# A change to a kernel

A Trainium2 kernel in raw Bass. Each change is traced through the code before it is run; then its result is given, and at the end why.

## The inputs

From the reference program:

~~~python
D_MODEL = 1024
BATCH = 1
SEQ = 512
DEPTH = 1
HEAD_DIM = 64
ROPE_THETA = 10000.0
RMS_EPS = 1e-6
NEG_INF = -1e30
Q_BLOCK = 64
A_HEADS = 8
IDX_HEADS = 8
IDX_DIM = 32
DSA_TOPK_MAX = 256
B_HEADS = 8
B_KV_HEADS = 2
B_GROUP = B_HEADS // B_KV_HEADS
CMP_LEN = 32
CMP_STRIDE = 16
CMP_HIDDEN = 128
SLC_LEN = 64
SLC_TOPN = 16
WINDOW = 512
N_GROUPS = 4
EXPERTS_PER_GROUP = 8
N_EXPERTS = N_GROUPS * EXPERTS_PER_GROUP
TOP_K_INNER = 2
D_EXPERT = 256
MOE_BLOCK = 256
IN_SPLITS = (A_HEADS * HEAD_DIM, HEAD_DIM, HEAD_DIM, IDX_HEADS * IDX_DIM, IDX_DIM, IDX_HEADS,
             B_HEADS * HEAD_DIM, 6 * B_KV_HEADS * HEAD_DIM, 3 * B_HEADS, D_MODEL, D_MODEL)
IN_WIDTH = sum(IN_SPLITS)
SPLIT_POINTS = tuple(int(v) for v in np.cumsum(IN_SPLITS)[:-1])
DEPTH_2 = 2
MIX_WIDTH = D_MODEL
ATT_WIDTH = MIX_WIDTH // 2
FOURIER_WIDTH = MIX_WIDTH - ATT_WIDTH
N_HEADS = 8
HEAD_DIM_2 = ATT_WIDTH // (2 * N_HEADS)
V_HEAD_DIM = 2 * HEAD_DIM_2
N_FGROUPS = 4
Q_BLOCK_2 = 128
def setup_inputs(seed=0):
    out = dict(first_inputs(seed))
    for name, value in second_inputs(seed + 1).items():
        if name != "x":
            out[name + "_2"] = value
    return out
def setup_inputs(seed=0):
    import zlib
    import numpy as np
    out = dict(_drawn_inputs(seed))
    spreads = {}
    factors = {'pe_k': 8.0,
     'b_group': 8.0,
     'b_expert': 8.0,
     'norm_final': 2.699,
     'ln_in_g_2': 5.126,
     'ln_in_b_2': 3.022,
     'subln_g_2': 38.45,
     'b_f_2': 34.529,
     'ln1_g_2': 3.953,
     'ln1_b_2': 3.587,
     'ln2_g_2': 3.871,
     'ln2_b_2': 10.131}
    for name, (base, spread) in spreads.items():
        noise = np.random.default_rng([zlib.crc32(name.encode()), seed]).standard_normal(out[name].shape)
        drawn = base * np.exp(spread * noise) if base else spread * noise
        out[name] = jnp.asarray(drawn.astype(out[name].dtype))
    for name, factor in factors.items():
        out[name] = (out[name] * factor).astype(out[name].dtype)
    return out
~~~

## The kernel

This version passes the check below. Parts that the changes do not touch are left out, as marked.

~~~python
from contextlib import ExitStack
import math
import numpy as np
import concourse.bass as bass
from concourse import mybir
F32 = mybir.dt.float32
F32R = mybir.dt.float32r
I32 = mybir.dt.int32
U32 = mybir.dt.uint32
ALU = mybir.AluOpType
ACT = mybir.ActivationFunctionType
AX = mybir.AxisListType.X
# ... lines 13 to 120 left out
    place, before, last, r = [], [], {}, 0
# ... lines 122 to 132 left out
def build_program(nc, io):
    with ExitStack() as ctx:
# ... lines 135 to 404 left out
        def hi_to(e, n):
            while halved["hi"] < n:
                i = halved["hi"]
                halved["hi"] += 1
                if i in WHOLE:
                    continue
                cell, of, n_landed = RX[i]
                e.wait_ge(*at(f"w_raw{of}", n_landed))
                if HB[i] is not None:
                    e.wait_ge(*at("w_used", HB[i] + 1))
                e.activation(flat(whi[HX[i]], i), flat(raw[cell], i), ACT.Copy).then_inc(sem("w_hi"), 1)
        def lo_to(e, n):
            while halved["lo"] < n:
                i = halved["lo"]
                halved["lo"] += 1
                if i in WHOLE:
                    continue
                e.wait_ge(*at("w_hi", halved_by(i)))
                e.tensor_tensor(flat(wlo[HX[i]], i), flat(raw[RX[i][0]], i), fr(flat(whi[HX[i]], i)), ALU.subtract).then_inc(sem("w_lo"), 1)
        def chunk(e, i):
            e.wait_ge(*at("w_lo", halved_by(i)))
            return view(whi[HX[i]], i), view(wlo[HX[i]], i)
        def landed_chunk(e, i):
            cell, of, n_landed = RX[i]
            e.wait_ge(*at(f"w_raw{of}", n_landed))
            return view(raw[cell], i)
        def mm3(e, out, xh, xl, yh, yl, start, stop):
            e.matmul(out, xh, yh, start=start, stop=False, skip_group_check=True)
            e.matmul(out, xh, yl, start=False, stop=False, skip_group_check=True)
            return e.matmul(out, xl, yh, start=False, stop=stop, skip_group_check=True)
        def gemm_tail(e, name, units, xhi, xlo, banks, behind):
            w = []
            for t in range(NT):
                sl = slice(t * P, t * P + P)
                for n, (i, ks) in enumerate(units):
                    if t == 0:
                        w.append(chunk(e, i))
                    hi, lo = w[n]
                    for kk, k in enumerate(ks):
                        end = n == len(units) - 1 and kk == len(ks) - 1
                        m = mm3(e, bank[banks[t]][:, :], xhi[:, k, sl], xlo[:, k, sl], hi[:, kk, :], lo[:, kk, :], False, end)
                    if t == 3:
                        m.then_inc(sem("w_used"), 1)
                if t < 3:
                    m.then_inc(sem("mm_" + name), 1)
                behind(t)
        def gemm_tok(e, name, c0, xhi, xlo, kt, width, banks, free, after=None, tail=0, behind=None, head=0):
            for j in range(len(banks)):
                last = tail if j == len(banks) - 1 else 0
                for s in range(0 if j else head, kt // 2 - last):
                    i = c0 + j * (kt // 2) + s
                    hi, lo = chunk(e, i)
                    for kk in range(2):
                        k = 2 * s + kk
                        for t in range(NT):
                            if k == 0:
                                free(e, j, t)
                            sl = slice(t * P, t * P + P)
                            m = mm3(e, bank[banks[j][t]][:, 0:width], xhi[:, k, sl], xlo[:, k, sl], hi[:, kk, :], lo[:, kk, :], k == 0, k == kt - 1)
                            if k == kt - 1 and t < 3:
                                m.then_inc(sem("mm_" + name), 1)
                    m.then_inc(sem("w_used"), 1)
                    if after:
                        after(e, j * (kt // 2) + s)
                if last:
                    ss = range(kt // 2 - last, kt // 2)
                    gemm_tail(e, name, [(c0 + j * (kt // 2) + s, (2 * s, 2 * s + 1)) for s in ss], xhi, xlo, banks[j], behind)
        def tok_done(e, name, c0, kt, j, t):
            if t < 3:
                e.wait_ge(*at("mm_" + name, 3 * j + t + 1))
            else:
                e.wait_ge(*at("w_used", c0 + (j + 1) * (kt // 2)))
        def gemm_feat(e, name, c0, xhi, xlo, kt, bs, free, after=None):
            for s in range(kt // 4):
                hi, lo = chunk(e, c0 + s)
                for kk in range(4):
                    k = 4 * s + kk
                    for f in range(2):
                        if k == 0:
                            free(e, f)
                        sl = slice(f * P, f * P + P)
                        m = mm3(e, bank[bs[f]][:, :], hi[:, kk, sl], lo[:, kk, sl], xhi[:, k, :], xlo[:, k, :], k == 0, k == kt - 1)
                        if k == kt - 1 and f == 0:
                            m.then_inc(sem("mm_" + name), 1)
                m.then_inc(sem("w_used"), 1)
                if after:
                    after(e, s)
        def feat_halves(e, name, c0, xhi, xlo, bs, u, amid):
            w = [chunk(e, c0), chunk(e, c0 + 1)]
            for half in range(2):
                c = slice(256 * half, 256 * half + 256)
                e.wait_ge(*at("tr_lo", 8 * u + 4 * half + 4))
                for f, k in [(f, k) for f in range(2) for k in range(8)] if half == 0 else [(f, k) for k in range(8) for f in range(2)]:
                    hi, lo = w[k // 4]
                    sl = slice(f * P, f * P + P)
                    m = mm3(e, bank[bs[f]][:, c], hi[:, k % 4, sl], lo[:, k % 4, sl], xhi[:, k, c], xlo[:, k, c], k == 0, k == 7)
                    if half == 1 and k == 7 and f == 0:
                        m.then_inc(sem("mm_" + name), 1)
                    if half == 0 and k == 7:
                        amid(f)
            m.then_inc(sem("w_used"), 2)
        def turn_pe(e, u, t, src, banks):
            for g in range(2):
                b = banks[2 * (t % 2) + g]
                if t > 1:
                    e.wait_ge(*(at("tr_lo", 8 * u + 2 * (t - 2) + g + 1) if u < 2 else at("tr_v", 6 * (u - 2) + 2 * (t - 2) + g + 1)))
                for k in range(4):
                    m = e.transpose(bank[b][:, k * P:k * P + P], src[:, (4 * g + k) * P:(4 * g + k + 1) * P], ident)
                m.then_inc(sem("tr_pe"), 1)
        def turn_act(e, u, t, hi, banks):
            for g in range(2):
                pv = bank[banks[2 * (t % 2) + g]][:, :].rearrange("p (k n) -> p k n", k=4)
                e.wait_ge(*at("tr_pe", 8 * u + 2 * t + g + 1))
                e.activation(hi[:, 4 * g:4 * g + 4, t * P:t * P + P], pv, ACT.Copy).then_inc(sem("tr_hi"), 1)
        def turn_dve(e, u, t, hi, lo, banks):
            for g in range(2):
                pv = bank[banks[2 * (t % 2) + g]][:, :].rearrange("p (k n) -> p k n", k=4)
                h, l = hi[:, 4 * g:4 * g + 4, t * P:t * P + P], lo[:, 4 * g:4 * g + 4, t * P:t * P + P]
                e.wait_ge(*at("tr_hi", 8 * u + 2 * t + g + 1))
                e.tensor_tensor(l, pv, fr(h), ALU.subtract).then_inc(sem("tr_lo"), 1)
        def ev_free(e, n, t, g):
            e.wait_ge(*at("tr_pe", 8 * (n + 2) + 2 * t + g + 1))
            e.wait_ge(*at("tr_lo", 8 * (n + 2) + (2 * t - 1 + g if t else 0)))
        def gained_act(e, n, t, hi, banks):
            for g in range(2 if t < 2 else 1):
                ev_free(e, n, t, g)
                for k in range(4):
                    m = e.activation(EV[g][:, k * P:k * P + P], bank[banks[2 * (t % 2) + g]][:, k * P:k * P + P], ACT.Identity,
                                     bias=LNT[:, n, 1, 4 * g + k:4 * g + k + 1], scale=LNT[:, n, 0, 4 * g + k:4 * g + k + 1])
                m.then_inc(sem("tr_v"), 1)
            if t == 3:
                e.wait_ge(*at("tr_v", 6 * n + 6))
                e.activation(hi[:, 0:4, t * P:t * P + P], EV[0].rearrange("p (k n) -> p k n", k=4), ACT.Copy).then_inc(sem("tr_hi"), 1)
        def gained_pool(e, n, t, hi):
            e.wait_ge(*at("tr_v", 6 * n + (2 * t + 1 if t < 2 else 5)))
            e.tensor_copy(hi[:, 0:4, t * P:t * P + P], EV[0].rearrange("p (k n) -> p k n", k=4)).then_inc(sem("tr_hp"), 1)
        def gained_dve(e, n, t, banks):
            ev_free(e, n, t, 1)
            for k in range(4):
                m = e.tensor_scalar(EV[1][:, k * P:k * P + P], bank[banks[2 * (t % 2) + 1]][:, k * P:k * P + P], LNT[:, n, 0, 4 + k:5 + k], LNT[:, n, 1, 4 + k:5 + k],
                                    ALU.mult, ALU.add)
            m.then_inc(sem("tr_h1"), 1)
        def gained_hi(e, n, t, hi):
            e.wait_ge(*(at("tr_v", 6 * n + 2 * t + 2) if t < 2 else at("tr_h1", 6 * n + 2 * t - 1)))
            e.tensor_copy(hi[:, 4:8, t * P:t * P + P], EV[1].rearrange("p (k n) -> p k n", k=4)).then_inc(sem("tr_h1"), 1)
        def gained_lo(e, n, t, hi, lo):
            for g in ((0, 1) if t < 3 else (1, 0)):
                h, l = hi[:, 4 * g:4 * g + 4, t * P:t * P + P], lo[:, 4 * g:4 * g + 4, t * P:t * P + P]
                if g == 1:
                    e.wait_ge(*at("tr_h1", 6 * n + (t + 1 if t < 2 else 2 * t)))
                elif t < 3:
                    e.wait_ge(*at("tr_hp", 3 * n + t + 1))
                else:
                    e.wait_ge(*at("tr_hi", 16 + n + 1))
                e.tensor_tensor(l, EV[g].rearrange("p (k n) -> p k n", k=4), fr(h), ALU.subtract).then_inc(sem("tr_lo"), 1)
        def settle(e, n, t, g, b):
            e.wait_ge(*at("tr_pe", 8 * (n + 2) + 2 * t + 2))
            ln_gain(e, n, t, g)
            e.wait_ge(*at("ln_ga", 4 * n + t + 1))
            e.tensor_tensor(Hs[:, t, :], Hs[:, t, :], b, ALU.add).then_inc(sem("ln_ov"), 1)
        SQUARES = [0, 4, 12]
        def rms_square(e, u, t, x, st, scr):
            if u + t > 0:
                e.wait_ge(*at("rms_sq", SQUARES[u] + t))
            e.activation(scr, x[:, t, :], ACT.Square, accum_out=st[:, 8 + t:9 + t]).then_inc(sem("rms_sq"), 1)
        def rms_mean(e, u, t, st):
            e.wait_ge(*at("rms_sq", SQUARES[u] + t + 1))
            e.tensor_scalar(st[:, 4 + t:5 + t], st[:, 8 + t:9 + t], 1.0 / D, 1e-6, ALU.mult, ALU.add).then_inc(sem("rms_ms"), 1)
        def rms_root(e, u, t, st):
            e.wait_ge(*at("rms_ms", 4 * u + t + 1))
            e.tensor_tensor(st[:, t:t + 1], st[:, 4 + t:5 + t], eps[:, 0:1], ALU.pow).then_inc(sem("rms_rs"), 1)
        ln_bn = lnb[:, 0:48].rearrange("p (t s w) -> p t s w", t=4, s=2)
        ln_mv = lnb[:, 48:56].rearrange("p (t w) -> p t w", t=4)
        ln_r, ln_n = lnb[:, 56:60], lnb[:, 60:64]
        def ln_half(e, t, s):
            e.bn_stats(ln_bn[:, t, s, :], Hs[:, t, 512 * s:512 * s + 512]).then_inc(sem("ln_c"), 1)
        def ln_stats(e, u, t):
            n = 12 * u + 3 * t if u == 0 else 12 * u + 4 + 2 * t
            for s in ((0, 1) if u == 0 else (1,)):
                ln_half(e, t, s)
                n += 1
            e.wait_ge(*at("ln_c", n))
            e.bn_aggr(ln_mv[:, t, :], ln_bn[:, t, :, :].rearrange("p s w -> p (s w)")).then_inc(sem("ln_c"), 1)
            e.wait_ge(*at("ln_c", n + 1))
            e.tensor_scalar(ln_n[:, t:t + 1], ln_mv[:, t, 1:2], 1e-5, None, ALU.add).then_inc(sem("ln_st"), 1)
        def ln_root(e, u, t):
            e.wait_ge(*at("ln_st", 4 * u + t + 1))
            e.tensor_tensor(ln_r[:, t:t + 1], ln_n[:, t:t + 1], eps[:, 0:1], ALU.pow).then_inc(sem("ln_rs"), 1)
        def ln_shift(e, u, t):
            e.wait_ge(*at("ln_rs", 4 * u + t + 1))
            e.tensor_scalar(ln_n[:, t:t + 1], ln_mv[:, t, 0:1], ln_r[:, t:t + 1], -1.0, ALU.mult, ALU.mult).then_inc(sem("ln_nm"), 1)
        def ln_apply(e, u, t):
            e.wait_ge(*at("ln_nm", 4 * u + t + 1))
            e.activation(Hs[:, t, :], Hs[:, t, :], ACT.Identity, bias=ln_n[:, t:t + 1], scale=ln_r[:, t:t + 1]).then_inc(sem("ln_ap"), 1)
        def ln_gain(e, u, t, g):
            e.wait_ge(*at("ln_ap", 4 * u + t + 1))
            e.tensor_tensor(Hs[:, t, :], Hs[:, t, :], g, ALU.mult).then_inc(sem("ln_ga"), 1)
        def ln_offset_pool(e, u, t, b):
            e.wait_ge(*at("ln_ga", 4 * u + t + 1))
            e.tensor_tensor(Hs[:, t, 0:384], Hs[:, t, 0:384], b[:, 0:384], ALU.add).then_inc(sem("ln_og"), 1)
        def ln_offset_dve(e, u, t, b):
            e.wait_ge(*at("ln_ga", 4 * u + t + 1))
            e.tensor_tensor(Hs[:, t, 384:1024], Hs[:, t, 384:1024], b[:, 384:1024], ALU.add).then_inc(sem("ln_ov"), 1)
        def vector_layer_norm(e, n, before, hi, lo, chunk_to, banks):
            for t in range(NT):
                before(e, t)
                ln_stats(e, n, t)
                ln_shift(e, n, t)
                if t == 3:
                    gained_dve(e, n, 2, banks)
# ... lines 615 to 632 stand in the diff
                ln_root(e, n, t)
                if t > 0:
                    gained_pool(e, n, t - 1, hi)
        def turns(e, n, banks):
            def one(t):
                e.wait_ge(*at("ln_ap", 4 * n + t + 1))
                turn_pe(e, n + 2, t, Hs[:, t, :], banks)
            return (lambda t: one(t - 1) if t > 0 else None), (lambda f: one(3) if f == 0 else None)
        def doubled(e, slot, src, n, rep):
            d = DUP[slot][:, 0:4 * rep * n].rearrange("p (t r n) -> p t r n", t=4, r=rep)
            return e.tensor_scalar(d, src.unsqueeze(2).broadcast_to([P, 4, rep, n]), 1.0, 1.0, ALU.mult, ALU.mult)
        def dup_tile(slot, n, rep, t):
            return DUP[slot][:, 0:4 * rep * n].rearrange("p (t m) -> p t m", t=4)[:, t, :]
        def stack_lo(e, out, hi, b, nrow, mcol):
            return e.scalar_tensor_tensor(out=out[0:nrow, :], in0=fr(hi[0:nrow, :]), scalar=mneg[0:nrow, mcol:mcol + 1], in1=bank[b][0:nrow, :],
                                          op0=ALU.mult, op1=ALU.add)
        def gpsimd_constants(e):
            c = Chain(e, *at("const"))
            c.inc(e.memset(ident, 0.0))
            c.wait()
            c.inc(e.affine_select(out=ident, in_=ident, compare_op=ALU.not_equal, fill=1.0, base=0, pattern=[[-1, P]], channel_multiplier=1))
            c.inc(e.memset(zeros, 0.0))
            c.inc(e.memset(mneg, 0.0))
            for p0, p1, col in ((64, 128, 0), (32, 64, 1), (64, 96, 2)):
                c.wait()
                c.inc(e.memset(mneg[p0:p1, col:col + 1], -1.0))
            c.wait()
            c.inc(e.memset(eps[:, 0:1], -0.5))
        xv = io["x"].rearrange("(t p) n -> p t n", p=P)
        B03 = (0, 1, 2, 3)
        B47 = (4, 5, 6, 7)
        HEAD = 3
        def sync_norm1(e):
            for t in (0, 2):
                e.dma_start(X[:, t, :], xv[:, t, :]).then_inc(sem(f"x{t}"), 16)
        def scalar_norm1(e):
            e.dma_start(g1, io["norm_mix"].partition_broadcast(P)).then_inc(sem("g1"), 16)
            for t in (1, 3):
                e.dma_start(X[:, t, :], xv[:, t, :]).then_inc(sem(f"x{t}"), 16)
            e.dma_start(ti[:, 0:4], io["c_pos"]).then_inc(sem("pos"), 16)
            e.dma_start(invf, io["c_invf"]).then_inc(sem("invf"), 16)
            for t in range(NT):
                e.wait_ge(*at(f"x{t}", 16))
                rms_square(e, 0, t, X, st1, scr1)
            for t in range(NT):
                turn_act(e, 0, t, HThi, B47)
                hi_to(e, HEAD)
        def vector_norm1(e):
            def scaled(t):
                e.wait_ge(*at("rms_rs", t + 1))
                e.scalar_tensor_tensor(out=XN1[t], in0=X[:, t, :], scalar=st1[:, t:t + 1], in1=g1,
                                       op0=ALU.mult, op1=ALU.mult).then_inc(sem("n1_xn"), 1)
            rms_mean(e, 0, 0, st1)
            e.wait_ge(*at("g1", 16))
            scaled(0)
            rms_mean(e, 0, 1, st1)
            rms_mean(e, 0, 2, st1)
            scaled(1)
            rms_mean(e, 0, 3, st1)
            for t in range(NT):
                turn_dve(e, 0, t, HThi, HTlo, B47)
                if t == 0:
                    lo_to(e, HEAD)
                if t < 2:
                    scaled(t + 2)
        def gpsimd_norm1(e):
            e.wait_ge(*at("const", 8))
            for t in range(NT):
                rms_root(e, 0, t, st1)
        def tensor_norm1(e):
            e.wait_ge(*at("const", 8))
            w = []
            def first_products(t):
                e.wait_ge(*at("tr_lo", 2 * t + 2))
                sl = slice(t * P, t * P + P)
                for s in range(HEAD):
                    if t == 0:
                        w.append(chunk(e, CH["proj"] + s))
                    hi, lo = w[s]
                    for kk in range(2):
# ... lines 713 to 737 left out
        def rope(e, c, x, nh, half, cs, sn, tm):
            n = 4 * nh * half
            tmp = [tm[:, i, 0:n].rearrange("p (t h d) -> p t h d", t=4, h=nh) for i in range(4)]
            xv_ = x.rearrange("p t (h two d) -> p t h two d", h=nh, two=2)
            cb = cs.unsqueeze(2).broadcast_to([P, 4, nh, half])
            sb = sn.unsqueeze(2).broadcast_to([P, 4, nh, half])
# ... lines 744 to 1030 left out
        def scalar_proj(e):
            for u in range(20):
                hi_to(e, u + HL)
# ... lines 1034 to 1050 left out
            for u in range(16):
                hi_to(e, min(c0 + u + HL, c0 + 16))
# ... lines 1053 to 1080 left out
        def vector_proj(e):
# ... lines 1082 to 1107 left out
            for u in range(20):
                lo_to(e, u + HL)
# ... lines 1110 to 1124 left out
            for u in range(16):
                lo_to(e, min(c0 + u + HL, c0 + 16))
# ... lines 1127 to 1263 left out
        def scalar_attention(e):
            for i in range(NB + 5):
# ... lines 1266 to 1284 left out
                if i == NB - 2:
                    hi_to(e, CH["branch"] + HL)
        def vector_attention(e):
            for p in range(2):
                att_turned(e, p)
            for i in range(NB + 6):
# ... lines 1291 to 1319 left out
                if i == NB - 2:
                    lo_to(e, CH["branch"] + HL)
# ... lines 1322 to 1364 left out
        def scalar_merge(e):
# ... lines 1366 to 1375 left out
            for i in range(4):
                hi_to(e, c0 + 2 * i + HL)
                hi_to(e, c0 + 2 * i + 1 + HL)
# ... lines 1379 to 1386 left out
            hi_to(e, CH["wout"] + 8)
        def vector_merge(e):
            c0 = CH["branch"]
            for i in range(4):
                lo_to(e, c0 + 2 * i + HL)
                lo_to(e, c0 + 2 * i + 1 + HL)
# ... lines 1393 to 1408 left out
            for u in range(4):
                lo_to(e, CH["wout"] + u + HL)
            for t in range(NT):
                merged(e, 0, t)
            lo_to(e, CH["wout"] + 8)
# ... lines 1414 to 1810 left out
        def scalar_experts(e):
# ... lines 1812 to 1841 left out
            hi_to(e, CH["mix0"] + HL)
        def vector_experts(e):
# ... lines 1844 to 1860 left out
            lo_to(e, CH["mix0"] + HL)
# ... lines 1862 to 1995 left out
        def scalar_final(e):
# ... lines 1997 to 2014 left out
            hi_to(e, CH["mix0"] + 1 + HL)
# ... lines 2016 to 2023 left out
        def vector_final(e):
# ... lines 2025 to 2045 left out
            lo_to(e, CH["mix0"] + 1 + HL)
# ... lines 2047 to 2248 left out
        def tensor_values(e, l, m_):
            p, half = m_ // 2, m_ % 2
            o = lb(l)[6][:, 256 * half:256 * half + 256]
            e.wait_ge(*at("m_h", NST * l + 2 * m_ + 2))
            e.wait_ge(*at("m_l", NST * l + 2 * m_ + 2))
            if half == 0 and p > 0:
# ... lines 2255 to 2294 left out
        def scalar_mixer(e, l):
# ... lines 2296 to 2306 left out
            hi_to(e, c0 + 3 + HL)
# ... lines 2308 to 2319 left out
            for s in range(NST + 3):
# ... lines 2321 to 2339 left out
                if s <= 12:
                    hi_to(e, c0 + 7 + s)
# ... lines 2342 to 2368 left out
        def vector_mixer(e, l):
# ... lines 2370 to 2387 left out
            lo_to(e, c0 + 6)
# ... lines 2389 to 2406 left out
            for s in range(NST + 3):
# ... lines 2408 to 2429 left out
                if s == 13:
                    e.wait_ge(*at("w_lo", halved_by(c0 + 17)))
                    lo_to(e, c0 + 19)
                if 8 <= s <= 16 and s % 4 == 0:
                    vector_normed(e, l, s // 4 - 2)
            lo_to(e, c0 + 20)
            vector_job(e, l, "M3")
            lo_to(e, c0 + 22)
# ... lines 2438 to 2481 left out
        def tensor_wo(e, l):
# ... lines 2483 to 2510 left out
            behind, amid = turns(e, 1 + 2 * l, swapped(l, B47))
            gemm_tail(e, f"wo{l}", [(c0 + n, (WO_K[n - 4], WO_K[n - 4] + 1)) for n in (5, 6, 7)], CThi, CTlo, swapped(l, B03), behind)
            feat_halves(e, f"fg{l}", CH[f"gu{l}"], NHhi, NHlo, swapped(l, (0, 1)), 3 + 2 * l, amid)
            meet(e)
        def scalar_wo(e, l):
            c0 = CH[f"wo{l}"]
            hi_to(e, c0 + 1 + HL)
            scalar_normed(e, l, 3)
            hi_to(e, c0 + 3 + HL)
# ... lines 2520 to 2522 left out
            hi_to(e, c0 + 9)
            e.wait_ge(*at("n_l", 4 * l + 4))
            scalar_layer_norm(e, 1 + 2 * l, NHhi, swapped(l, B47), c0 + 10)
            hi_to(e, c0 + 12)
# ... lines 2527 to 2536 left out
        def vector_wo(e, l):
            c0 = CH[f"wo{l}"]
            lo_to(e, c0 + 1 + HL)
            vector_normed(e, l, 3)
            for n in range(2, 4):
                lo_to(e, c0 + n + HL)
            for t in range(NT):
                residual(e, f"wo{l}", c0, 8, 0, t, swapped(l, B47))
            lo_to(e, c0 + 9)
            vector_layer_norm(e, 1 + 2 * l, lambda e, t: residual(e, f"wo{l}", c0, 8, 1, t, swapped(l, B03)), NHhi, NHlo, c0 + 10, swapped(l, B47))
            lo_to(e, c0 + 12)
# ... lines 2548 to 2551 left out
        def tensor_ffn(e, l):
# ... lines 2553 to 2570 left out
            behind, amid = turns(e, 2, B47) if l == 0 else (no_wait, no_wait)
            gemm_tok(e, f"dn{l}", CH[f"dn{l}"], FAh, FAl, 22, 512, [swapped(l, B47), swapped(l, B03)], free_down, after_down, tail=3, behind=behind)
            if l == 0:
                feat_halves(e, "fh1", CH["mix1"], NHhi, NHlo, (0, 1), 4, amid)
            meet(e)
        def scalar_ffn(e, l):
            e.dma_start(gD, io["ln2_g_2"][l:l + 1, :].rearrange("a n -> (a n)").partition_broadcast(P)).then_inc(sem("gD"), 16)
            e.dma_start(bD, io["ln2_b_2"][l:l + 1, :].rearrange("a n -> (a n)").partition_broadcast(P)).then_inc(sem("gD"), 16)
            for i in range(11):
                o, c0 = 4 * ((i + l) % 2), CH[f"gu{l}"] + 4 * i
                hi_to(e, c0 + 1 + HL)
# ... lines 2582 to 2592 left out
                hi_to(e, min(c0 + 3 + HL, len(chunks)))
# ... lines 2594 to 2596 left out
            hi_to(e, min(CH[f"dn{l}"] + 23, len(chunks)))
            if l == 0:
                scalar_layer_norm(e, 2, NHhi, B47, CH["mix1"] + 2)
                hi_to(e, CH["mix1"] + 4)
# ... lines 2601 to 2604 left out
        def vector_ffn(e, l):
            for i in range(11):
                o, c0 = 4 * ((i + l) % 2), CH[f"gu{l}"] + 4 * i
                lo_to(e, c0 + 3 + HL)
# ... lines 2609 to 2620 left out
            lo_to(e, c0 + 10 + HL)
            for t in range(NT):
                residual(e, f"dn{l}", c0, 22, 0, t, swapped(l, B47))
            lo_to(e, min(c0 + 23, len(chunks)))
            last = lambda e, t: residual(e, f"dn{l}", c0, 22, 1, t, swapped(l, B03))
            if l == 0:
                vector_layer_norm(e, 2, last, NHhi, NHlo, CH["mix1"] + 2, B47)
                lo_to(e, CH["mix1"] + 4)
# ... lines 2629 to 2772 left out
~~~

## The check

Each version is built for the chip and then run in the instruction-level simulator with its race detector on. The run must end, and the outputs must be finite and agree with the reference within bounds. A version can fail by a data race, a semaphore race, a deadlock, NaN or inf, wrong values, a read of memory that it has not written, or a refusal by the build. The simulator fills memory that was never written with NaN and refuses most reads of bytes that still belong to an earlier tile.

## Change 1, to the kernel above

~~~diff
--- before.py
+++ after.py
@@ -615,18 +615,16 @@
                 if t > 0:
                     gained_hi(e, n, t - 1, hi)
                     gained_lo(e, n, t - 1, hi, lo)
-                if t == 2:
-                    lo_to(e, chunk_to)
             gained_dve(e, n, 3, banks)
             gained_hi(e, n, 3, hi)
             gained_lo(e, n, 3, hi, lo)
+            lo_to(e, chunk_to)
         def scalar_layer_norm(e, n, hi, banks, chunk_to):
             for t in range(NT):
                 if t > 0:
                     gained_act(e, n, t - 1, hi, banks)
-                if t == 2:
-                    hi_to(e, chunk_to)
                 ln_apply(e, n, t)
+            hi_to(e, chunk_to)
             gained_act(e, n, 3, hi, banks)
         def gpsimd_layer_norm(e, n, hi):
             for t in range(NT):
~~~

### Trace

1. The diff, in order.
   - Hunk line 1, `vector_layer_norm`: `lo_to(e, chunk_to)` leaves the `t == 2` trip and goes after `gained_lo(e, n, 3, hi, lo)`. It touches semaphore `w_lo` and the `wlo` cells of the last chunks before `chunk_to`.
   - Hunk line 2, `scalar_layer_norm`: `hi_to(e, chunk_to)` leaves the `t == 2` trip and goes between `ln_apply(e, n, 3)` and `gained_act(e, n, 3, ...)`. It touches `w_hi`, `w_used` waits, `w_raw*` waits and the `whi` cells.

2. Which chunks move? In `vector_wo`, the call before the norm is `lo_to(e, c0 + 9)`, which halves indices up to c0+8. The norm gets `chunk_to` = c0+10, so its `lo_to` halves c0+9. Could an earlier call already have covered c0+9? The last one before is `lo_to(e, c0 + n + HL)` with n = 3, that is c0+3+HL. HL is not printed. In `vector_merge`, `lo_to(e, CH["wout"] + u + HL)` runs to u = 3 and is followed by `lo_to(e, CH["wout"] + 8)`, which suggests HL of at most 4; c0+7 then stays below c0+10. So c0+9 is most likely still unhalved when the norm begins.

3. Who reads c0+9? `tensor_wo` runs `gemm_tail` over units n = 5, 6, 7, the last of wo's eight chunks (two column halves, `kt // 2` = 4 each). Then comes `feat_halves(..., CH[f"gu{l}"], ...)`, whose first line is `w = [chunk(e, c0), chunk(e, c0 + 1)]`. If gu follows wo, these are wo's c0+8 and c0+9. `chunk` waits `e.wait_ge(*at("w_lo", halved_by(i)))`. The assignment of `CH` is left out, but the `+ 9`, `+ 10`, `+ 12` sequence around the norm fits it. `feat_halves` reads both `hi` and `lo` halves, so these are not `WHOLE` chunks.

4. Scalar side, n = 1. Trips are: `ln_apply` 0; `gained_act` 0, `ln_apply` 1; `gained_act` 1, `ln_apply` 2; `gained_act` 2, `ln_apply` 3; then `hi_to`; then `gained_act` 3. Does `gained_act` 2 hang on chunk c0+9? It waits in `ev_free` for `tr_pe` >= 24+4+1 = 29. That is tile 2's transpose, issued by `behind(3)`, which calls `one(2)` inside `gemm_tail`, before `feat_halves`. It needs `ln_ap` = 4+3 = 7, given by `ln_apply` 2. No new chunk is involved. `hi_to` then waits only for landed raw data and for an older `w_used`, and still precedes `gained_act` 3. This half of the change only delays `w_hi`.

5. Vector side, n = 1. At t = 3, `before` waits for the wo products, `ln_stats` and `ln_shift` run, `gained_dve(e, n, 2, banks)` waits for `tr_pe` >= 24+4+2 = 30, which `one(2)` supplies. `gained_hi` 2 and `gained_lo` 2 follow. After the loop comes `gained_dve(e, n, 3, banks)`: `ev_free(e, 1, 3, 1)` waits for `tr_pe` >= 24+6+1+1 = 32.

6. Who raises `tr_pe` to 31 and 32? Only `turn_pe` for tile 3, through `one(3)`. The lambda is `lambda f: one(3) if f == 0 else None`, passed as `amid`. `feat_halves` calls `amid(f)` at `half == 0 and k == 7`, after the eight products of f = 0. Those stand behind `w = [chunk(e, c0), chunk(e, c0 + 1)]` on the same tensor queue. So tile 3's turn comes only after the tensor engine passes the `w_lo` wait for c0+9.

7. Does anything else raise `w_lo` for that chunk? Only `lo_to` increments it in the printed code, and after the change that call sits below `gained_dve` 3, `gained_hi` 3 and `gained_lo` 3. Vector needs `tr_pe` 32 before `lo_to`; tensor needs `w_lo` before `tr_pe` 31. Before the change, `lo_to` ran at t = 2 and its increment needed nothing of tile 3's turn. The moved line closes a cycle. Scalar stops as well, in `gained_act` 3, which waits `tr_pe` >= 31.

8. Second site, `vector_ffn` with l = 0: `lo_to(min(c0 + 23, len(chunks)))` covers dn's 22 chunks and the first mix1 chunk; `CH["mix1"] + 2` leaves mix1+1 for the norm. `feat_halves(e, "fh1", CH["mix1"], ...)` waits for it before `amid`. The cycle has the same shape, with n = 2. It lies later than wo0.

9. Races from the move? `lo_to` still waits `w_hi`, and `hi_to` still waits `w_used` before overwriting; no ordering wait was removed. Operands are unchanged.

10. Weighing: the first fault is the cycle at wo0, independent of timing: tensor on `w_lo` for c0+9, vector on `tr_pe` 32. The remaining doubt is the unprinted HL and `CH`. The forecast is a deadlock.

Verdict before the run: it deadlocks (chance of passing: 3 in 100).

### Result

The version deadlocked.

~~~text
DeadlockException: Deadlock detected!
simulate(): machine quiescent with 5 timeline(s) still parked — deadlock:
  Core 0: PL waits for ACT, ACT waits for PE, PE waits for PL.
  The program has branches, so an instruction said to be still to come may never run.
  Core 0: PL is stuck at I-2490 (EventSemaphore, just before kernel.py:2646): s_meet (Sem185) is 1 and must be >= 4. ACT I-16792 (Drain, just before kernel.py:2575) would add 1, but comes 10 instructions after I-16779, where ACT is stuck; 14 more instructions would add to it.
  Core 0: ACT is stuck at I-16779 (EventSemaphore, just before kernel.py:532): s_tr_pe (Sem160) is 30 and must be >= 31. PE I-9491 (Matmult, kernel.py:512) would add 1, but comes 29 instructions after I-9461, where PE is stuck; 17 more instructions would add to it.
  Core 0: PE is stuck at I-9461 (EventSemaphore, just before kernel.py:432): s_w_lo (Sem107) is 79 and must be >= 80. PL I-2555 (TensorTensor, kernel.py:2456) would add 1, but comes 35 instructions after I-2490, where PL is stuck; 156 more instructions would add to it.
  Core 0: DVE is stuck at I-20545 (EventSemaphore, just before kernel.py:544): s_tr_pe (Sem160) is 30 and must be >= 32. PE I-9491 (Matmult, kernel.py:512) would add 1, but comes 29 instructions after I-9461, where PE is stuck; 17 more instructions would add to it.
  Core 0: SP is stuck at I-636 (DMACopy, kernel.py:399): s_w_lo (Sem107) is 79 and must be >= 80. PL I-2555 (TensorTensor, kernel.py:2456) would add 1, but comes 35 instructions after I-2490, where PL is stuck; 156 more instructions would add to it.
~~~

## Trying a fix

Step 7 found this cycle: PE stands at `s_w_lo` 79 of 80 in `chunk`, and DVE at `s_tr_pe` 30 of 32 in `ev_free`, above the moved `lo_to`. ACT lacks 31; PL waits at `s_meet`. The halving must precede `gained_dve(e, n, 3, banks)`, which also serves step 8's site.

~~~diff
--- before.py
+++ after.py
@@ -616,8 +616,8 @@
                     gained_hi(e, n, t - 1, hi)
                     gained_lo(e, n, t - 1, hi, lo)
+            lo_to(e, chunk_to)
             gained_dve(e, n, 3, banks)
             gained_hi(e, n, 3, hi)
             gained_lo(e, n, 3, hi, lo)
-            lo_to(e, chunk_to)
         def scalar_layer_norm(e, n, hi, banks, chunk_to):
             for t in range(NT):
~~~

Before `lo_to`, DVE now needs only `tr_pe` 30, which `behind(3)` supplies ahead of `feat_halves`. ACT reaches `hi_to` after `ln_apply` 3, whose `ln_shift` stands earlier on DVE, so `w_hi` can arrive. PE then passes `chunk` and turns tile 3. Waits, operands and counts stay the same. The remaining risk is an ordering in left-out lines, such as a raw cell's reload that depends on the later halving; it weighs little. Chance of passing: 94 in 100.

The patched version passed the check.

The pass confirms that moving the three `gained_*` lines of tile 3 behind `lo_to(e, chunk_to)` breaks the cycle, also at the l = 0 norm; the patched version was not run on a chip.

It cures the fault and gives up only the change's place for `lo_to` behind `gained_lo` 3. The forecast's "DVE now needs only `tr_pe` 30" is false: `gained_lo` 2 also waits for `tr_hp` 3·1 + 2 + 1 = 6.

## Why change 1 failed

The deciding rule comes from the code: each queue meets its waits in program order, so a halving that PE awaits before tile 3's turn must not stand on DVE behind a wait for that turn. Before the change, the place of `lo_to` in trip 2 protected these lines.

The Trainium skill's page "Debugging Trainium Hangs" lists unsatisfiable semaphore waits as a cause of hangs, so a chip would hang too (not run).

The trace in hindsight. Steps 5 to 7 decided it, and they hold. Recounted: `tr_pe` 29 and 30 for tile 2, 31 and 32 for tile 3, and `ln_ap` 7, all right.

Steps 2 and 3 rested on a guess at HL and at the `CH` layout, both left out. The result bears the forecast out: PE is stuck one short on `w_lo`, with `tr_pe` at 30. The report draws PE's edge to PL, not to DVE, because it names a later PL instruction at the left-out line 2456 that would also raise `w_lo`. Step 7 could see only `lo_to`. That DVE's `lo_to` gives the missing increment is shown by the patch, which moves only that call and passed. Step 8's second site, l = 0 in `vector_ffn`, was not reached in the failing run. The patched version calls the same repaired helper there and passed.

To carry over. When work that feeds another engine is moved later past a wait, check whether that wait's increment depends, directly or through other engines, on an instruction that stands behind the consumer's wait for the moved work on its in-order queue; check the matching producer (`hi_to` for `lo_to`) in the same way.
